# A change to a kernel

A Trainium2 kernel in raw Bass. Each change is traced through the code before it is run; then its result is given, and at the end why.

## The inputs

From the reference program:

~~~python
D_MODEL = 1024
BATCH = 1
SEQ = 512
DEPTH = 1
N_MIXERS = 4
N_SSD_LAYERS = (DEPTH + N_MIXERS - 1) // N_MIXERS
N_GLA_LAYERS = (DEPTH + N_MIXERS - 2) // N_MIXERS
N_RWKV_LAYERS = (DEPTH + N_MIXERS - 3) // N_MIXERS
N_S5_LAYERS = (DEPTH + N_MIXERS - 4) // N_MIXERS
DEEPNORM_ALPHA = (2 * DEPTH) ** 0.25
DEEPNORM_BETA = (8 * DEPTH) ** -0.25
LN_EPS = 1e-5
RMS_EPS = 1e-5
SSD_D_INNER = 2 * D_MODEL
SSD_HEAD_DIM = 64
SSD_N_HEADS = SSD_D_INNER // SSD_HEAD_DIM
SSD_N_GROUPS = 4
SSD_D_STATE = 128
SSD_CONV = 4
SSD_CHUNK = 64
SSD_CONV_DIM = SSD_D_INNER + 2 * SSD_N_GROUPS * SSD_D_STATE
SSD_IN_DIM = SSD_D_INNER + SSD_CONV_DIM + SSD_N_HEADS
GLA_N_HEADS = 4
GLA_D_K = D_MODEL // 2
GLA_D_V = D_MODEL
GLA_GATE_RANK = 16
GLA_TAU = 16.0
GLA_CHUNK = 64
GLA_IN_DIM = 2 * GLA_D_K + 2 * GLA_D_V + GLA_GATE_RANK
RWKV_HEAD_DIM = 64
RWKV_N_HEADS = D_MODEL // RWKV_HEAD_DIM
RWKV_DECAY_LORA = 64
RWKV_A_LORA = 64
RWKV_GATE_LORA = 160
RWKV_GN_EPS = 64e-5
TOP_K = 2
~~~

The reference program's inputs, by name, type and shape:

~~~text
x: float32 [1, 512, 1024]
c: float32 [1, 1024]
ada_w: float32 [1, 1024, 6144]
ada_b: float32 [1, 6144]
ln1_g: float32 [1, 1024]
ln1_b: float32 [1, 1024]
ln2_g: float32 [1, 1024]
ln2_b: float32 [1, 1024]
ssd_w_in: float32 [1, 1024, 5152]
ssd_conv_w: float32 [1, 4, 3072]
ssd_conv_b: float32 [1, 3072]
ssd_dt_bias: float32 [1, 32]
ssd_a_log: float32 [1, 32]
ssd_d: float32 [1, 32]
ssd_norm_g: float32 [1, 2048]
ssd_w_out: float32 [1, 2048, 1024]
gla_w_in: float32 [0, 1024, 3088]
gla_w_gate: float32 [0, 16, 512]
gla_b_gate: float32 [0, 512]
gla_norm_g: float32 [0, 1024]
gla_w_out: float32 [0, 1024, 1024]
rwkv_mu: float32 [0, 6, 1024]
rwkv_w_in: float32 [0, 3, 1024, 1024]
rwkv_w0: float32 [0, 1024]
rwkv_w_w1: float32 [0, 1024, 64]
rwkv_w_w2: float32 [0, 64, 1024]
rwkv_a0: float32 [0, 1024]
rwkv_w_a1: float32 [0, 1024, 64]
rwkv_w_a2: float32 [0, 64, 1024]
rwkv_w_g1: float32 [0, 1024, 160]
rwkv_w_g2: float32 [0, 160, 1024]
rwkv_k_k: float32 [0, 1024]
rwkv_k_a: float32 [0, 1024]
rwkv_r_k: float32 [0, 16, 64]
rwkv_gn_g: float32 [0, 1024]
rwkv_gn_b: float32 [0, 1024]
rwkv_w_out: float32 [0, 1024, 1024]
s5_w_in: float32 [0, 1024, 1024]
s5_a_re: float32 [0, 64, 64]
s5_a_im: float32 [0, 64, 64]
s5_log_dt: float32 [0, 64]
s5_b_re: float32 [0, 64, 64, 16]
s5_b_im: float32 [0, 64, 64, 16]
s5_c_re: float32 [0, 64, 16, 64]
s5_c_im: float32 [0, 64, 16, 64]
s5_d: float32 [0, 1024]
s5_w_glu: float32 [0, 1024, 2048]
s5_w_out: float32 [0, 1024, 1024]
moe_w_up: float32 [1, 16, 1024, 2048]
moe_w_down: float32 [1, 16, 1024, 1024]
router_w: float32 [1024, 16]
router_b: float32 [16]
~~~

## The kernel

This version passes the check below. Parts that the changes do not touch are left out, as marked.

~~~python
from contextlib import ExitStack
import numpy as np
import concourse.bass as bass
from concourse import mybir
F32 = mybir.dt.float32
F32R = mybir.dt.float32r
I32 = mybir.dt.int32
ALU = mybir.AluOpType
ACT = mybir.ActivationFunctionType
AX = mybir.AxisListType
ds = bass.ds
P = 128
D = 1024
T = 512
DC = D // P
TT = T // P
G = 4
HG = 8
HD = 64
NS = 128
DI = 2048
GW = DI // G
NTAP = 4
XBC = 2
NT = XBC + GW // P
# ... lines 26 to 33 left out
CONSTS = 16
# ... lines 35 to 37 left out
ROWS = 2 * T
BLOCKS = ROUNDS * E
def build(nc, x, c, ada_w, ada_b, ln1_g, ln1_b, ln2_g, ln2_b, w_in, conv_w, conv_b, dt_bias, a_log,
          d_skip, norm_g, w_out, w_up, w_down, router_w, router_b, out):
    ctx = ExitStack()
    with ctx:
        def space(stack, name, words, dtype):
            whole = stack.enter_context(nc.sbuf_tensor(name, [P, words], dtype))
            top = [0]
            def place(n, at=None):
                if at is None:
                    at = top[0]
                    top[0] += n
                assert at + n <= words, (name, at + n)
                return whole[:, at:at + n]
            place.top = top
# ... lines 54 to 60 stand in the diff
        before = place(P)
        iota = place(P)
        taps = place(120).rearrange("p (k j) -> p k j", k=5)
# ... lines 64 to 69 stand in the diff
        ccol = place(DC)
        cact = place(DC)
        onep = place(4)
        gmask = place(4)
        every8 = place(HG)
# ... lines 75 to 77 left out
        aneg = place(1)
        tok = place(TT * 96).rearrange("p (c s h) -> p c s h", c=TT, s=3)
        elast = place(HG * G * TT).rearrange("p (j n) -> p j n", j=HG)
        oacc = place(TT * D).rearrange("p (t n) -> p t n", t=TT)
# ... lines 82 to 88 left out
        both = place
        nblk_i = ctx.enter_context(nc.sbuf_tensor("nblk_i", [1, 2], I32))
        h2d = nc.dram_tensor("h2d", (T, D), F32).ap()
        ydram = nc.dram_tensor("ydram", (ROWS, D), F32).ap()
        half = ExitStack()
        place = space(half, "early", 8 * D, F32)
# ... lines 95 to 98 left out
        place = space(half, "raw", 2 * DC * D, F32)
# ... lines 100 to 102 left out
        place = space(half, "ssd_r", 2 * DC * T + 4 * D + 2 * 4 * T + G * T + HG, F32R)
        hin = place(2 * DC * T).rearrange("p (s k t) -> p s k t", s=2, k=DC)
        wsplit = place(4 * D).rearrange("p (u s n) -> p u s n", u=2, s=2)
        ysplit = place(2 * 4 * T).rearrange("p (s k t) -> p s k t", s=2, k=4)
        acg = place(G * T).rearrange("p (g t) -> p g t", g=G)
        every8r = place(HG)
        place = space(half, "ssd", 23724, F32)
# ... lines 110 to 115 left out
        yT = place(4 * T).rearrange("p (k t) -> p k t", k=4)
# ... lines 117 to 119 left out
        adaA = [a for k in range(4) for a in (place(2 * D, adaA_at + k * 2 * D), early[:, k, :])]
# ... lines 121 to 134 left out
        gtaps = place(5 * NT).rearrange("p (k j) -> p k j", k=5)
        gnd = place(8).rearrange("p (s j) -> p s j", s=2)
# ... lines 137 to 151 left out
        squares = [ebc[:, 0, :], ebc[:, 1, :]] + [mh[:, i].rearrange("p c t -> p (c t)") for i in range(2)]
        accA = place(2 * D, state_at)
        wdt = place(DC * 32, m_at).rearrange("p (k n) -> p k n", k=DC)
        dtsplit = [ysplit[:, part, 0, 0:DC * 32].rearrange("p (k n) -> p k n", k=DC) for part in range(2)]
        rows = place(2 * P, m_at + 256).rearrange("p (s n) -> p s n", s=2)
        dtv = [place(T, m_at + 512 * (i + 1)) for i in range(5)]
        stk = place(T, m_at + 512 * 6)
        half.close()
        half = ExitStack()
        place = space(half, "moe", 21000, F32)
# ... lines 162 to 169 left out
        place.top[0] = ring_at + 14 * D
# ... lines 171 to 196 left out
        place = space(half, "moe_r", 21200, F32R)
# ... lines 198 to 204 left out
        place = space(half, "moe_i", 2 * (BLOCKS + 2) + 2, I32)
# ... lines 206 to 209 left out
        ps = ctx.enter_context(nc.psum_tensor("ps", [P, 8, 512], F32))
        bank = lambda i: ps[:, i, :]
# ... lines 212 to 219 stand in the diff
        s_uh, s_ul, s_unit = sems("s_uh s_ul s_unit")
        s_cv0, s_tap, s_cv, s_silu, s_gtap, s_zc, s_zs = sems("s_cv0 s_tap s_cv s_silu s_gtap s_zc s_zs")
        s_cb, s_cbm, s_btr, s_btok, s_xtr, s_xdt, s_xw, s_gc = sems("s_cb s_cbm s_btr s_btok s_xtr s_xdt s_xw s_gc")
        s_st, s_stu, s_stm = sems("s_st s_stu s_stm")
        s_abc, s_seg, s_dec, s_e, s_m, s_ch = sems("s_abc s_seg s_dec s_e s_m s_ch")
        s_y, s_y1, s_yz, s_sq, s_sqs, s_ms = sems("s_y s_y1 s_yz s_sq s_sqs s_ms")
        s_var, s_sqrt, s_rs, s_yh, s_yl = sems("s_var s_sqrt s_rs s_yh s_yl")
        s_out, s_oacc, s_adau, s_bc, s_bcu = sems("s_out s_oacc s_adau s_bc s_bcu")
        s_adap, s_modt, s_rwp, s_rws, s_rwc, s_wo, s_prex, s_xfa, s_xfd, s_diag = sems("s_adap s_modt s_rwp s_rws s_rwc s_wo s_prex s_xfa s_xfd s_diag")
        s_n, s_fold, s_var1, s_sd1, s_shift, s_nrm, s_sum, s_lasth, s_lastl, s_row, s_done = sems("s_n s_fold s_var1 s_sd1 s_shift s_nrm s_sum s_lasth s_lastl s_row s_done")
        ld_zero, s_first, s_h2f, s_x1p, s_pool = sems("ld_zero s_first s_h2f s_x1p s_pool")
        s_h2t, s_h2tc, s_lg, s_mx, s_ex, s_mask, s_pos, s_nblk = sems("s_h2t s_h2tc s_lg s_mx s_ex s_mask s_pos s_nblk")
        s_wh, s_wl, s_wu = sems("s_wh s_wl s_wu")
        s_tab, s_tabc, s_sel, s_idxp, s_idx, s_gix, s_six, s_ready = sems("s_tab s_tabc s_sel s_idxp s_idx s_gix s_six s_ready")
        s_gate0, ld_h2, ld_g, ld_sc = sems("s_gate0 ld_h2 ld_g ld_sc")
        s_xgt, s_xeh, s_xel, s_gate, s_hid, s_hp, s_hTh, s_hTl, s_ye = sems("s_xgt s_xeh s_xel s_gate s_hid s_hp s_hTh s_hTl s_ye")
# ... lines 236 to 242 left out
        mod_bank = lambda p: (0, 7)[p % 2]
# ... lines 244 to 252 left out
        def groups(run, body, last):
            with run.Fori(0, G - 1) as g:
                body(g)
            last(G - 1)
        ZU, XU, OU = ZT, NT, 4
# ... lines 258 to 269 left out
            return 16 * (MU // RING) * b + 16 * (i // RING)
        @block.sync
# ... lines 272 to 288 stand in the diff
                    sp.wait_ge(s_ul, u - 1)
                sp.dma_start(stage[:, slot, :].rearrange("p (k n) -> p k n", k=DC), w_v[:, :, ds(col, P)]).then_inc(ld_u[slot], 16)
            def load_x(g, i):
                load_tile(unit_x(g, i), i % 2, g * NS + (COL_B, COL_C)[i] if i < XBC else g * GW + (COL_X + (i - XBC) * P))
            for i in range(NT):
                load_x(0, i)
            wo_v = w_out.rearrange("l (g k p) n -> p (l g) k n", p=P, k=4)
            def ada_piece(g, k):
                sp.wait_ge(s_adau, DC * g + max(k, 1))
                sp.dma_start(ada[:, k % 2, :], adaA_v[:, k, ds(g * D + 2 * D, D)]).then_inc(ld_ada[k % 2], 16)
            def load_bias(g):
                sp.dma_start(modr[:, ds(g, 1), :].rearrange("p a n -> p (a n)"),
                             ada_b[0:1, ds(g * D + 2 * D, D)].broadcast_to([P, D])).then_inc(ld_bg, 16)
            def mod_piece(k):
                if k == 2:
                    sp.wait_ge(s_silu, NT * G)
                elif k == 3:
                    sp.wait_ge(s_y, 4 * G)
                elif k == 4:
                    sp.wait_ge(s_ms, G)
                sp.dma_start(pieces[k], adaA_v[:, k, ds((G - 1) * D + 2 * D, D)]).then_inc(ld_adaA[k], 16)
# ... lines 310 to 446 left out
        def _(pool):
# ... lines 448 to 455 left out
            sel_of(causal, ALU.is_ge, 0, [[1, P]], -1).then_inc(s_const, 1)
            sel_of(before, ALU.is_ge, -1, [[1, P]], -1).then_inc(s_const, 1)
            sel_of(ident, ALU.is_equal, 0, [[1, P]], -1).then_inc(s_const, 1)
            sel_of(gmask, ALU.is_ge, 0, [[-HG, G]], 1).then_inc(s_const, 1)
            sel_of(earlier, ALU.is_ge, -1, [[1, 4], [-1, 4]], 0).then_inc(s_const, 1)
            sel_of(later, ALU.is_ge, -1, [[-1, 4], [1, 4]], 0).then_inc(s_const, 1)
            pool.wait_ge(s_const, 10)
            pool.affine_select(out=gmask, in_=gmask, compare_op=ALU.is_ge, fill=0.0, base=HG - 1,
                               pattern=[[HG, G]], channel_multiplier=-1).then_inc(s_const, 1)
            pool.memset(halves[0:2, :], 1.0).then_inc(s_const, 1)
            pool.wait_ge(s_const, 14)
            pool.affine_select(out=halves[0:2, :], in_=halves[0:2, :], compare_op=ALU.is_ge, fill=0.0, base=0,
                               pattern=[[1, P]], channel_multiplier=-HD).then_inc(s_const, 1)
            pool.wait_ge(s_const, 15)
            pool.affine_select(out=halves[0:2, :], in_=halves[0:2, :], compare_op=ALU.is_ge, fill=0.0, base=HD - 1,
                               pattern=[[-1, P]], channel_multiplier=HD).then_inc(s_const, 1)
            def unit_low(u, slot, to=None):
                to = wsplit[:, slot] if to is None else to
                pool.wait_ge(s_uh, u + 1)
                pool.tensor_tensor(to[:, 1, :], stage[:, slot, :], to[:, 0, :].bitcast(F32), ALU.subtract).then_inc(s_ul, 1)
            pool.wait_ge(s_dth, 1)
            pool.tensor_tensor(dtsplit[1], wdt, dtsplit[0].bitcast(F32), ALU.subtract).then_inc(s_dtl, 1)
            for k in range(0, DC, 2):
                pool.wait_ge(s_hinh, k + 1)
                pool.tensor_tensor(hin[:, 1, k, :], hraw[:, k % 4, :], hin[:, 0, k, :].bitcast(F32), ALU.subtract).then_inc(s_hinl, 1)
# ... lines 481 to 493 stand in the diff
                    pool.wait_ge(s_y, 4 * g + (h - 4) // 2 + 1)
                pool.tensor_tensor(ch[:, h % 4, :], cT[:, P:], ebc[:, h % 2, P:], ALU.mult).then_inc(s_ch, 1)
            def turn(g, last):
                heads_after = {1: (0, 1), 2: (2,), 3: (3,), 4: (4, 5), 5: (6, 7)}
                for i in range(TU - (XU if last else 0)):
# ... lines 499 to 501 left out
                    if i == (5 if last else 7):
                        for q in (1, 2, 3):
                            pool.wait_ge(s_sq, 4 * g + q + 1)
                            if q > 1:
                                pool.wait_ge(s_sqs, 3 * g + q - 1)
                            pool.tensor_tensor(squares[0], squares[0], squares[q], ALU.add).then_inc(s_sqs, 1)
# ... lines 508 to 513 left out
            def gather(n):
                pool.wait_ge(s_idx, n + 1)
                pool.wait_ge(s_xgt, 2 * n)
                pool.tensor_copy(gix, idx[:, ds(n, 1), 0]).then_inc(s_gix, 1)
# ... lines 518 to 583 left out
        def _(act):
            act.sem_inc(s_e, 1)
            act.dma_start(rows[0:96, 0, :], conv_w.rearrange("a k (j p) -> (a k j) p", p=P)).then_inc(ld_small, 16)
            act.dma_start(rows[96:120, 0, :], conv_b.rearrange("a (j p) -> (a j) p", p=P)).then_inc(ld_small, 16)
# ... lines 588 to 593 stand in the diff
            act.dma_start(wdt, w_in.rearrange("l (k p) n -> p (l k) n", p=P)[:, :, COL_DT:COL_DT + 32]).then_inc(ld_wdt, 16)
            act.wait_ge(ld_c, 16)
            act.activation(cact, ccol, ACT.Silu).then_inc(s_cact, 1)
            def unit_high(u, slot, nth):
                act.wait_ge(ld_u[slot], 16 * nth)
                if not (isinstance(u, int) and u < 2):
                    act.wait_ge(s_unit, u - 1)
# ... lines 601 to 607 stand in the diff
                act.activation(hin[:, 0, k, :], hraw[:, k % 4, :], ACT.Identity).then_inc(s_hinh, 1)
                if k == 4:
# ... lines 610 to 612 left out
            act.activation(dtv[0][0:32], ps[0:32, 3, :], ACT.Identity, bias=dtb[0:32]).then_inc(s_prea, 1)
            act.wait_ge(s_pre, 1)
            act.activation(dtv[1][0:32], dtv[1][0:32], ACT.Exp, scale=-1.0).then_inc(s_prea, 1)
            act.wait_ge(s_pre, 2)
            act.activation(dtv[4][0:32], dtv[2][0:32], ACT.Ln).then_inc(s_prea, 1)
            def turn_unit(g, i):
                unit_high(TU * g + (XU + i), i % 2, TU // 2 * g + (XU // 2 + i // 2 + 1))
            def conv0(g, i):
                act.wait_ge(s_unit, unit_x(g, i) + 1)
                if i == 0:
                    act.wait_ge(s_gtap, 3 * g + 3)
                if i >= 2 or not (isinstance(g, int) and g == 0):
                    act.wait_ge(s_silu, NT * g + i - 1)
                act.activation(conv[:, i % 2, :], bank(i % 2), ACT.Identity, bias=gtaps[:, 4, i:i + 1],
                               scale=gtaps[:, 3, i:i + 1]).then_inc(s_cv0, 1)
            def silu(g, i):
                act.wait_ge(s_cv, NT * g + i + 1)
                to = bT if i == 0 else cT if i == 1 else xT[:, i - XBC, :]
                act.activation(to, conv[:, i % 2, :], ACT.Silu).then_inc(s_silu, 1)
            def zcopy(g, i):
                act.wait_ge(s_unit, unit_z(g, i) + 1)
                act.activation(yT[:, i, :], bank(i % 2), ACT.Identity).then_inc(s_zc, 1)
            def exps(g, h):
                act.wait_ge(s_seg, HG * g + h + 1)
                act.activation(seg[:, h % 2], seg[:, h % 2], ACT.Exp).then_inc(s_dec, 1)
                if h >= 2:
                    act.wait_ge(s_ch, HG * g + h - 1)
                act.activation(ebc[:, h % 2, :], bank(2 + h % 2), ACT.Exp).then_inc(s_e, 1)
            def square(g, q):
                act.wait_ge(s_yz, 4 * g + q + 1)
# ... lines 643 to 648 stand in the diff
                act.activation(btok, bank4(5), ACT.Identity).then_inc(s_btok, 1)
                act.wait_ge(s_yl, 4 * g + 1)
# ... lines 651 to 667 left out
                for j in range(2):
                    act.activation(yT[:, 2 * j:2 * j + 2, :], yT[:, 2 * j:2 * j + 2, :], ACT.Silu).then_inc(s_zs, 1)
# ... lines 670 to 674 left out
                if not last:
                    silu(g + 1, 0)
# ... lines 677 to 686 stand in the diff
                act.wait_ge(s_var, g + 2)
                act.activation(rstd4, rstd4, ACT.Sqrt).then_inc(s_sqrt, 1)
# ... lines 689 to 691 left out
                if last:
                    act.wait_ge(s_abc, HG * G)
                    for i in (6, 7):
                        act.wait_ge(ld_u[i % 2], 16 * (TU // 2 * g + (XU // 2 + i // 2 + 1)))
                        act.activation(wlate[i - 6][:, 0, :], stage[:, i % 2, :], ACT.Identity).then_inc(s_uh, 1)
                else:
# ... lines 698 to 701 left out
                    silu(g + 1, 4)
                    silu(g + 1, 5)
# ... lines 704 to 718 stand in the diff
            conv0(0, 4)
            turn_unit(0, 0)
# ... lines 721 to 725 left out
            act.activation(elast, elast, ACT.Exp).then_inc(s_el, 1)
            groups(act, lambda g: turn(g, False), lambda g: turn(g, True))
            def half_rows(h):
# ... lines 729 to 731 left out
                act.activation(preT[h % 4], bank4(turn_bank(h)), ACT.Identity).then_inc(s_h2tc, 1)
# ... lines 733 to 735 left out
            def fold_diagonals():
                act.wait_ge(s_rwp, 1)
                act.wait_ge(s_yz, 4 * G)
                act.wait_ge(s_y, 4 * G)
# ... lines 740 to 826 left out
            act.activation(lnr, lnr, ACT.Identity, scale=ALPHA).then_inc(s_fold, 1)
# ... lines 828 to 837 left out
            act.activation(rows2[:, 0, :], yblk, ACT.Identity).then_inc(s_lasth, 1)
            for t in range(TT):
                act.wait_ge(s_var1, TT + t + 1)
                act.activation(rstd[:, t:t + 1], mv[:, t, 1:2], ACT.Sqrt, bias=epsc).then_inc(s_sd1, 1)
                if t < TT - 1:
                    act.wait_ge(s_shift, TT + t + 1)
                    act.activation(first[t], first[t], ACT.Identity, scale=rstd[:, t:t + 1]).then_inc(s_nrm, 1)
        @block.vector
# ... lines 846 to 868 stand in the diff
                half = column_half(accA, n)
                dve.scalar_tensor_tensor(half, column_half(adaA[DC - 1], n), cact[:, DC - 1:DC], half, ALU.mult, ALU.add).then_inc(s_adaA, 1)
            modcol = lambda k, a: modc[:, 4 * (k // 2) + 2 * a + k % 2:4 * (k // 2) + 2 * a + k % 2 + 1]
            def hin_low(k):
                dve.wait_ge(s_hinh, k + 1)
                dve.tensor_tensor(hin[:, 1, k, :], hraw[:, k % 4, :], hin[:, 0, k, :].bitcast(F32), ALU.subtract).then_inc(s_hinv, 1)
            for k in range(DC):
# ... lines 876 to 883 stand in the diff
                dve.tensor_scalar(hraw[:, k % 4, :], bank(x_bank(k)), modcol(k, 1), modcol(k, 0),
                                  ALU.mult, ALU.add).then_inc(s_hraw, 1)
# ... lines 886 to 896 stand in the diff
                    s = NTAP - 1 - k
                    if n:
                        dve.wait_ge(s_tap, 2 * (NT * g + i) + n)
                    op = dve.scalar_tensor_tensor(conv[:, i % 2, s:], ps[:, i % 2, 0:T - s], gtaps[:, k, i:i + 1],
                                                  conv[:, i % 2, s:], ALU.mult, ALU.add)
                    op.then_inc(s_cv if n == 2 else s_tap, 1)
            def seg_head(g, h):
                dve.wait_ge(s_abc, HG * g + h + 1)
                if h >= 2:
                    dve.wait_ge(s_m, HG * g + h - 1)
                for k in range(TT):
                    a = gtok[:, k, 0, h:h + 1]
                    op = dve.tensor_scalar(seg[:, h % 2, k, :], ps[:, 2 + h % 2, k * P:(k + 1) * P], a, a, ALU.min, ALU.subtract)
                op.then_inc(s_seg, 1)
            def mix_head(g, h):
                dve.wait_ge(s_dec, HG * g + h + 1)
                if h == 0:
                    dve.wait_ge(s_cbm, g + 1)
# ... lines 915 to 917 left out
            def ada_piece(g, k):
                dve.wait_ge(ld_ada[k % 2], 16 * (4 * g + k // 2 + 1 + k % 2))
                if k == 0:
                    dve.tensor_scalar(acc, ada[:, 0, :], cact[:, 0:1], None, ALU.mult).then_inc(s_adau, 1)
# ... lines 922 to 959 left out
            def residual(n, t):
# ... lines 961 to 965 left out
                dve.wait_ge(s_oacc, 8 * (G - 1) + i + 2)
# ... lines 967 to 972 left out
            def skip(g, q):
# ... lines 974 to 977 left out
                dve.scalar_tensor_tensor(yt, xT[:, q, :], gnd[:, 1, q:q + 1], bank(6 + q % 2), ALU.mult, ALU.add).then_inc(s_y1, 1)
            def gate(g, q):
                yt = seg[:, q % 2].rearrange("p c t -> p (c t)")
# ... lines 981 to 986 stand in the diff
                dve.tensor_copy(gnd[:, 1, :], dskip[:, ds(4 * g, 4)]).then_inc(s_gc, 1)
                dve.wait_ge(s_gc, 4 * g + 3)
                dve.wait_ge(s_cb, g + 1)
                dve.tensor_tensor(cbm, bank4(4), causal.unsqueeze(1).broadcast_to([P, TT, P]), ALU.mult).then_inc(s_cbm, 1)
                for k in range(TT):
                    dve.wait_ge(s_xtr, TT * g + k + 1)
                    src = bank(x_banks[k]).rearrange("p (h n) -> p h n", h=HG)
                    col = lambda n: gtok[:, k, n, :].unsqueeze(2).broadcast_to([P, HG, HD])
                    dve.tensor_tensor(xdt[:, k, :].rearrange("p (h n) -> p h n", h=HG), src, col(1), ALU.mult).then_inc(s_xdt, 1)
                    if k < 3:
                        dve.tensor_tensor(xw[:, k, :].rearrange("p (h n) -> p h n", h=HG), src, col(2), ALU.mult).then_inc(s_xw, 1)
                dve.wait_ge(s_el, 1)
                dve.tensor_copy(gel, elast[:, :, ds(TT * g, TT)]).then_inc(s_gc, 1)
                dve.wait_ge(s_gc, 4 * g + 4)
                for h in range(HG):
# ... lines 1002 to 1006 left out
                if not last:
                    xbc_taps(g + 1)
                dve.wait_ge(s_m, HG * g + HG - 1)
                skip(g, 0)
                mix_head(g, HG - 1)
                dve.wait_ge(s_m, HG * g + HG)
# ... lines 1013 to 1015 left out
                if not last:
                    xbc_tile(g + 1, 0)
                    xbc_tile(g + 1, 1)
                skip(g, 2)
                gate(g, 2)
# ... lines 1021 to 1028 stand in the diff
                dve.wait_ge(s_ms, g + 1)
                dve.tensor_scalar(rstd4, ps[:, 4, 0:TT], 1.0 / GW, EPS, ALU.mult, ALU.add).then_inc(s_var, 1)
                if not last:
                    xbc_tile(g + 1, 3)
# ... lines 1033 to 1035 left out
                dve.reciprocal(rstd4, rstd4).then_inc(s_rs, 1)
                if not last:
                    xbc_tile(g + 1, 4)
                    ada_piece(g, 2)
                    ada_piece(g, 3)
                    xbc_tile(g + 1, 5)
# ... lines 1042 to 1044 left out
                if last:
                    router_weights()
                    dve.wait_ge(ld_x, 32 * TT)
# ... lines 1048 to 1052 left out
                for n in range(0 if last else 2):
                    for t in range(TT):
# ... lines 1055 to 1058 left out
                        if n == 0 and t == 0:
                            dve.wait_ge(ld_zero, 32)
                        o = oacc[:, t, n * 512:(n + 1) * 512]
                        dve.scalar_tensor_tensor(o, bank(out_bank(t)), rstd4[:, t:t + 1], o, ALU.mult, ALU.add).then_inc(s_oacc, 1)
                        if n and t in (1, 2):
                            gate_row(g, t - 1, t - 1)
# ... lines 1065 to 1073 stand in the diff
                pre[0] += 1
                op.then_inc(s_pre, 1)
                dve.wait_ge(s_pre, pre[0])
            step(dve.scalar_tensor_tensor(ev, v, -1.0, v, ALU.mult, ALU.max))
            dve.wait_ge(s_prea, 3)
# ... lines 1079 to 1091 stand in the diff
            dve.tensor_copy(stk[32:64], v)
            for k in range(TT):
                op = dve.tensor_tensor_scan(stk[0:32, k * P:(k + 1) * P], ones[0:32, :],
                                            cv[:, k * P:(k + 1) * P], 0.0, ALU.mult, ALU.add)
# ... lines 1096 to 1115 stand in the diff
            dve.tensor_copy(elast, ps[:, 4, 0:P].rearrange("p (j n) -> p j n", j=HG)).then_inc(s_tok, 1)
            xbc_tile(0, 5)
            dve.wait_ge(s_tok, 2)
            groups(dve, lambda g: turn(g, False), lambda g: turn(g, True))
            def scale(t):
                dve.wait_ge(s_sd1, t + 1)
                link(dve.reciprocal(rstd[:, t:t + 1], rstd[:, t:t + 1]))
# ... lines 1123 to 1128 left out
            def low(b, i):
                dve.wait_ge(s_wh, moe_unit(b, i) + 1)
                dve.tensor_tensor(wr[:, part_slot(i), 1, :], ring[i % RING], wr[:, part_slot(i), 0, :].bitcast(F32), ALU.subtract).then_inc(s_wl, 1)
# ... lines 1132 to 1307 left out
            def finish(t):
# ... lines 1309 to 1312 left out
                dve.reciprocal(rstd[:, t:t + 1], rstd[:, t:t + 1]).then_inc(s_shift, 1)
# ... lines 1314 to 1318 left out
            dve.wait_ge(ld_ln, 16 * 4)
# ... lines 1320 to 1325 left out
        def _(pe):
            mm = nc.tensor.matmul
            pe.wait_ge(s_const, CONSTS)
            def x_chunk(k):
# ... lines 1330 to 1356 stand in the diff
                return wsplit[:, slot, 0, :].rearrange("p (k n) -> p k n", k=k), wsplit[:, slot, 1, :].rearrange("p (k n) -> p k n", k=k)
            def tile(u, slot, to):
                pe.wait_ge(s_ul, u + 1)
                wh, wl = parts(slot, DC, P)
                for k in range(DC):
                    mm(to, wh[:, k, :], hin[:, 0, k, :], start=(k == 0), stop=False)
                    mm(to, wh[:, k, :], hin[:, 1, k, :], start=False, stop=False)
                    op = mm(to, wl[:, k, :], hin[:, 0, k, :], start=False, stop=(k == DC - 1))
                op.then_inc(s_unit, 1)
            def xbc_tile(g, i):
                if i >= 2:
                    pe.wait_ge(s_cv, NT * g + i - 1)
                elif not isinstance(g, int):
                    pe.wait_ge(s_zc, ZT * (g - 1) + i + 3)
                tile(unit_x(g, i), i % 2, bank(i % 2))
# ... lines 1372 to 1381 left out
            for k in range(DC):
                pe.wait_ge(s_hinv if k % 2 else s_hinl, k // 2 + 1)
                mm(ps[0:32, 3, :], dtsplit[0][:, k, :], hin[:, 0, k, :], start=(k == 0), stop=False)
# ... lines 1385 to 1401 stand in the diff
                mm(bank(2 + h % 2), every8r[:, h:h + 1].broadcast_to([P, P]),
                   acg[:, ds(g, 1), :].rearrange("p a t -> p (a t)"), start=True, stop=True).then_inc(s_abc, 1)
            def state_sum(g, k):
# ... lines 1405 to 1409 left out
                mm(bank(5), btok[:, k, :], xw[:, k, :], start=True, stop=True).then_inc(s_st, 1)
            def y_pair(g, q):
                pe.wait_ge(s_m, HG * g + 2 * q + 2)
                pe.wait_ge(s_ch, HG * g + 2 * q + 2)
# ... lines 1414 to 1426 left out
            def mod_piece(k):
                pe.wait_ge(ld_adaA[k], 16 * 2)
                for n in range(2):
                    op = mm(bank(2 + n), cact[:, k:k + 1].broadcast_to([P, P]), pieces[k][:, n * 512:(n + 1) * 512], start=(k == 0), stop=(k == DC - 1))
                    if k == DC - 1:
                        op.then_inc(s_bc, 1)
                if k < DC - 1:
                    op.then_inc(s_adap, 1)
            def project(n, t):
                i = n * TT + t
                if i == 0:
                    pe.wait_ge(s_zc, ZT * G)
                elif i == 2:
                    pe.wait_ge(s_var, G + 1)
                elif i >= 3:
                    pe.wait_ge(s_oacc, 8 * (G - 1) + 1 + i - 2)
                for kk in range(2):
                    if t == 0:
                        pe.wait_ge(s_ul, unit_o(G - 1, 2 * n + kk, True) + 1)
# ... lines 1446 to 1451 stand in the diff
                        mm(bank(wo_bank(i)), yh, wl, start=False, stop=False)
                        op = mm(bank(wo_bank(i)), yl, wh, start=False, stop=(k == 3))
                op.then_inc(s_wo, 1)
            def half_turned(h):
# ... lines 1456 to 1459 left out
                for k in range(4):
                    op = nc.tensor.transpose(ps[:, turn_bank(h), k * P:(k + 1) * P], xt[:, t, n * 512 + k * P:n * 512 + (k + 1) * P], ident)
                op.then_inc(s_h2t, 1)
            def half_logits(h):
# ... lines 1464 to 1467 left out
                for k in range(4):
                    op = mm(ps[:, 5, t * E:(t + 1) * E], preT[h % 4][:, k, :], rwc[:, 4 * n + k, :], start=(h == 0 and k == 0), stop=(h == 2 * TT - 1 and k == 3))
                op.then_inc(s_lg, 1)
            def fold_row(i):
                if i == 3:
                    pe.wait_ge(s_fold, 1)
                else:
                    pe.wait_ge(s_oacc, 8 * (G - 1) + 1 + (7, 6, 8)[i])
                pe.wait_ge(s_diag, i // 2 + 1)
                n = i % 2
                mm(bank(fold_bank[i]), ones, diag[i // 2][:, 4 * n:4 * n + 4, :].rearrange("p k n -> p (k n)"), start=True, stop=True).then_inc(s_rws, 1)
            def last_projection():
                pe.wait_ge(s_bcu, 2 * (G - 1) + 1)
                for a in range(2):
                    for k in range(DC):
                        r = (a * DC + k) * 32
# ... lines 1484 to 1493 stand in the diff
                project(0, 2)
                half_turned(0)
                project(0, 3)
                half_turned(1)
                project(1, 0)
                half_logits(0)
                half_turned(2)
                project(1, 1)
                half_logits(1)
                half_turned(3)
                project(1, 2)
                half_logits(2)
                half_turned(4)
                project(1, 3)
                half_logits(3)
                half_turned(5)
                half_logits(4)
                half_turned(6)
                half_logits(5)
                fold_row(0)
                fold_row(1)
                half_turned(7)
                half_logits(6)
                half_logits(7)
                fold_row(2)
                fold_row(3)
# ... lines 1520 to 1524 left out
            def turn(g, last):
# ... lines 1526 to 1562 left out
                if not last:
                    xbc_tile(g + 1, 0)
                    xbc_tile(g + 1, 1)
                if last:
                    last_projection()
# ... lines 1568 to 1588 stand in the diff
                    if q == 0:
                        pe.wait_ge(s_e, HG * g + HG + 1)
                    wh, wl = parts(q % 2, 2, 512)
                    for t in range(TT):
# ... lines 1593 to 1595 left out
                        for k2 in range(2):
                            k = 2 * kk + k2
                            mm(bank(out_bank(t)), ysplit[:, 0, k, tt], wh[:, k2, :], start=(k == 0), stop=False)
                            mm(bank(out_bank(t)), ysplit[:, 0, k, tt], wl[:, k2, :], start=False, stop=False)
                            op = mm(bank(out_bank(t)), ysplit[:, 1, k, tt], wh[:, k2, :], start=False, stop=(k == 3))
# ... lines 1601 to 1611 left out
            mm(ps[:, 7, 0:TT * E], before, mask.rearrange("p t e -> p (t e)"), start=False, stop=True).then_inc(s_pos, 1)
# ... lines 1613 to 1794 left out
~~~

## The check

Each version is built for the chip and then run in the instruction-level simulator with its race detector on. The run must end, and the outputs must be finite and agree with the reference within bounds. A version can fail by a data race, a semaphore race, a deadlock, NaN or inf, wrong values, a read of memory that it has not written, or a refusal by the build. The simulator fills memory that was never written with NaN and refuses most reads of bytes that still belong to an earlier tile. The race detector takes semaphore waits and drains, with what follows from them, as order. Queue order serves between TensorE's matmuls and transposes, except in the row-tile case below; on another engine it does not order a compute instruction's write after an earlier compute instruction's read, whatever the distance. It also counts as data races, when nothing orders them, two engines on one PSUM bank and 32-partition quadrant, reads included; two matmuls from different row tiles of one tiling mode into one bank and quadrant; and two Pool instructions in which different Q7 cores both read or both write the same 16 partitions, the cores being counted from each operand's start partition. A wait on an engine's compute instruction covers its earlier compute instructions. Most reads of SBUF or PSUM bytes last written under another tensor's name are refused, padding included.

## Change 1, to the kernel above

~~~diff
--- before.py
+++ after.py
@@ -54,7 +54,7 @@
             return place
         def sem(name):
             return ctx.enter_context(nc.semaphore(name))
-        place = space(ctx, "both", 10174 + TT, F32)
+        place = space(ctx, "both", 10190 + TT, F32)
         ident = place(P)
         ones = place(P)
         causal = place(P)
@@ -64,6 +64,7 @@
         normg32 = place(32)
         normg, ln1gc, ln1bc = normg32[:, 0:16], normg32[:, 16:24], normg32[:, 24:32]
         modc = place(2 * DC)
+        modb = place(2 * DC)
         rowa, rowb = modc[:, 0:DC], modc[:, DC:]
         sums2 = place(2 * E).rearrange("p (a e) -> p a e", a=2)
         dskip = place(16)
@@ -212,8 +213,8 @@
         bank4 = lambda i: ps[:, i, :].rearrange("p (c t) -> p c t", c=4)
         def sems(names):
             return [sem(n) for n in names.split()]
-        ld_c, ld_small, ld_x, ld_wdt, ld_b0, ld_bg, ld_ln, ld_r, ld_out = sems("ld_c ld_small ld_x ld_wdt ld_b0 ld_bg ld_ln ld_r ld_out")
-        s_const, s_cact, s_acc0, s_adaA, s_modp, s_rowp, s_rowc = sems("s_const s_cact s_acc0 s_adaA s_modp s_rowp s_rowc")
+        ld_c, ld_small, ld_x, ld_wdt, ld_bg, ld_ln, ld_r, ld_out = sems("ld_c ld_small ld_x ld_wdt ld_bg ld_ln ld_r ld_out")
+        s_const, s_cact, s_adaA, s_modp, s_rowp, s_rowc = sems("s_const s_cact s_adaA s_modp s_rowp s_rowc")
         s_xtp, s_hraw, s_hinh, s_hinl, s_hinv = sems("s_xtp s_hraw s_hinh s_hinl s_hinv")
         s_dth, s_dtl, s_dtp, s_dtv, s_pre, s_prea = sems("s_dth s_dtl s_dtp s_dtv s_pre s_prea")
         s_tokp, s_tok, s_el = sems("s_tokp s_tok s_el")
@@ -272,17 +273,15 @@
         def _(sp):
             sp.dma_start(ccol, c.rearrange("a (p k) -> p (a k)", k=DC)).then_inc(ld_c, 16)
             adaA_v = ada_w.rearrange("l (p k) n -> p (l k) n", k=DC)
-            for t in range(TT):
-                sp.dma_start(oacc[:, t, :], x[0, t * P:(t + 1) * P, :]).then_inc(ld_x, 16)
             for k in range(DC):
+                if k == DC - 2:
+                    for t in range(TT):
+                        sp.dma_start(oacc[:, t, :], x[0, t * P:(t + 1) * P, :]).then_inc(ld_x, 16)
                 if k < DC - 1:
                     sp.dma_start(adaA[k], adaA_v[:, k, 0:2 * D]).then_inc(ld_adaA[k], 16)
                 else:
                     for n in range(2):
                         sp.dma_start(column_half(adaA[k], n), column_half(adaA_v[:, k, 0:2 * D], n)).then_inc((ld_adaA[k], ld_ada[1])[n], 16)
-                if k == 0:
-                    sp.wait_ge(s_acc0, 2)
-                    sp.dma_start(accA[0:1, :], ada_b[0:1, 0:2 * D]).then_inc(ld_b0, 16)
             w_v = w_in.rearrange("l (k p) n -> p (l k) n", p=P)
             def load_tile(u, slot, col):
                 if not (isinstance(u, int) and u < 2):
@@ -481,13 +480,10 @@
                 if k == 4:
                     unit_low(0, 0)
             unit_low(1, 1)
+            pool.wait_ge(s_xtp, DC)
+            pool.memset(oacc, 0.0).then_inc(s_const, 1)
             for i in range(2, XU):
                 unit_low(i, i % 2)
-            pool.wait_ge(s_xtp, DC)
-            pool.memset(oacc, 0.0).then_inc(s_const, 1)
-            pool.wait_ge(s_const, CONSTS + 1)
-            for a in range(2):
-                pool.dma_start(ydram.rearrange("(a t p) n -> p a t n", a=2, p=P)[:, a], oacc).then_inc(ld_zero, 16)
             def decayed_c(g, h):
                 pool.wait_ge(s_e, HG * g + h + 2)
                 if h >= 4:
@@ -588,6 +584,7 @@
             act.dma_start(rows[0:16, 1, :], norm_g.rearrange("a (j p) -> (a j) p", p=P)).then_inc(ld_small, 16)
             act.dma_start(rows[16:24, 1, :], ln1_g.rearrange("a (j p) -> (a j) p", p=P)).then_inc(ld_small, 16)
             act.dma_start(rows[24:32, 1, :], ln1_b.rearrange("a (j p) -> (a j) p", p=P)).then_inc(ld_small, 16)
+            act.dma_start(rows[32:48, 1, :], ada_b[:, 0:2 * D].rearrange("a (j p) -> (a j) p", p=P)).then_inc(ld_small, 16)
             act.dma_start(dsrow[0:2, :], d_skip.rearrange("a (j two) -> two (a j)", two=2)).then_inc(ld_small, 16)
             act.dma_start(dtb[0:32, :], dt_bias.rearrange("a h -> h a")).then_inc(ld_small, 16)
             act.dma_start(aneg[0:32, :], a_log.rearrange("a h -> h a")).then_inc(ld_small, 16)
@@ -601,7 +598,7 @@
                 act.activation(wsplit[:, slot, 0, :], stage[:, slot, :], ACT.Identity).then_inc(s_uh, 1)
             act.wait_ge(ld_wdt, 16)
             act.activation(dtsplit[0], wdt, ACT.Identity).then_inc(s_dth, 1)
-            act.wait_ge(ld_small, 16 * 8)
+            act.wait_ge(ld_small, 16 * 9)
             act.activation(aneg[0:32, :], aneg[0:32, :], ACT.Exp).then_inc(s_prea, 1)
             for k in range(DC):
                 act.wait_ge(s_hraw, k + 1)
@@ -643,6 +640,8 @@
                 if q == 0:
                     act.wait_ge(s_ch, HG * g + HG)
                 act.activation(squares[q], yT[:, q, :], ACT.Square).then_inc(s_sq, 1)
+            def y_high(g, q):
+                act.activation(ysplit[:, 0, q, :], yT[:, q, :], ACT.Identity, scale=gnd[:, 0, q:q + 1]).then_inc(s_yh, 1)
             def turn(g, last):
                 turn_unit(g, 1)
                 act.wait_ge(s_btr, g + 1)
@@ -677,10 +676,15 @@
                     conv0(g + 1, 1)
                     turn_unit(g, 7)
                     silu(g + 1, 1)
+                if last:
+                    y_high(g, 0)
+                    y_high(g, 1)
                 square(g, 2)
+                if last:
+                    y_high(g, 2)
                 square(g, 3)
-                for q in range(4):
-                    act.activation(ysplit[:, 0, q, :], yT[:, q, :], ACT.Identity, scale=gnd[:, 0, q:q + 1]).then_inc(s_yh, 1)
+                for q in range(3 if last else 0, 4):
+                    y_high(g, q)
                 if not last:
                     conv0(g + 1, 2)
                     turn_unit(g, 8)
@@ -704,15 +708,26 @@
                     turn_unit(g, 12)
                     turn_unit(g, 13)
                     turn_unit(g + 1, 0)
+            act.wait_ge(s_prea, 4)
+            act.wait_ge(s_pre, 3)
+            act.activation(dtv[2][0:32], dtv[4][0:32], ACT.Exp, scale=-1.0).then_inc(s_prea, 1)
             for i in range(2):
                 conv0(0, i)
                 unit_high(i + 2, i % 2, 2)
+            act.wait_ge(s_const, CONSTS + 1)
+            for a in range(2):
+                act.dma_start(ydram.rearrange("(a t p) n -> p a t n", a=2, p=P)[:, a], oacc).then_inc(ld_zero, 16)
+            act.wait_ge(s_pre, 8)
+            act.activation(ysplit[0:32, 0, 1, :], stk[0:32], ACT.Identity).then_inc(s_prea, 1)
+            act.wait_ge(s_pre, 9)
+            act.activation(dtv[1][0:32], dtv[1][0:32], ACT.Exp).then_inc(s_prea, 1)
             silu(0, 0)
             silu(0, 1)
             conv0(0, 2)
             unit_high(4, 0, 3)
-            act.wait_ge(s_pre, 10)
-            act.activation(dtv[1][0:32], dtv[1][0:32], ACT.Exp).then_inc(s_prea, 1)
+            act.wait_ge(s_dtv, 4)
+            for g in range(G):
+                act.activation(acg[0:64, g, :], ysplit[0:64, 0, 1, :].bitcast(F32), ACT.Identity, scale=gmask[0:64, g:g + 1]).then_inc(s_prea, 1)
             conv0(0, 3)
             unit_high(5, 1, 3)
             silu(0, 2)
@@ -846,23 +861,38 @@
         def _(dve):
             for s in (s_oacc, s_var, s_stu, s_adau, s_yl, s_bcu, s_ye):
                 dve.sem_inc(s, 1)
-            dve.memset(accA, 0.0).then_inc(s_acc0, 1)
-            dve.wait_ge(s_acc0, 1)
-            dve.memset(accA[32:33, D:2 * D], 1.0).then_inc(s_acc0, 1)
-            dve.memset(acg.bitcast(F32), 0.0)
-            dve.wait_ge(s_cact, 1)
-            dve.wait_ge(ld_b0, 16)
-            dve.wait_ge(s_rowp, 3)
-            dve.tensor_copy(taps, ps[:, 0, 0:120].rearrange("p (k j) -> p k j", k=5)).then_inc(s_rowc, 1)
-            dve.tensor_copy(normg32, ps[:, 0, 128:160]).then_inc(s_rowc, 1)
-            dve.tensor_copy(dskip, ps[:, 0, 192:208]).then_inc(s_rowc, 1)
+            def xbc_taps(g):
+                dve.tensor_copy(gtaps[:, :, 0:1], taps[:, :, ds(g + 16, 1)]).then_inc(s_gtap, 1)
+                dve.tensor_copy(gtaps[:, :, 1:2], taps[:, :, ds(g + 20, 1)]).then_inc(s_gtap, 1)
+                dve.tensor_copy(gtaps[:, :, 2:NT], taps[:, :, ds(4 * g, 4)]).then_inc(s_gtap, 1)
+                dve.wait_ge(s_gtap, 3 * g + 3)
+            dve.memset(acg.bitcast(F32), 0.0).then_inc(s_rowc, 1)
             dve.wait_ge(s_const, CONSTS)
             dve.tensor_copy(gmask[32:64, :], gmask[0:32, :]).then_inc(s_rowc, 1)
+            dve.tensor_reduce(every8, ident.rearrange("p (a j) -> p j a", j=HG), AX.X, ALU.add).then_inc(s_rowc, 1)
+            dve.wait_ge(s_rowc, 3)
+            dve.tensor_copy(every8r, every8).then_inc(s_rowc, 1)
+            dve.wait_ge(s_cact, 1)
             for k in range(DC - 1):
                 dve.wait_ge(ld_adaA[k], 16)
-                if k:
+                if k == 0:
+                    dve.tensor_scalar(accA, adaA[0], cact[:, 0:1], None, ALU.mult).then_inc(s_adaA, 1)
+                else:
                     dve.wait_ge(s_adaA, k)
-                dve.scalar_tensor_tensor(accA, adaA[k], cact[:, k:k + 1], accA, ALU.mult, ALU.add).then_inc(s_adaA, 1)
+                    dve.scalar_tensor_tensor(accA, adaA[k], cact[:, k:k + 1], accA, ALU.mult, ALU.add).then_inc(s_adaA, 1)
+                if k == DC - 3:
+                    pairs4 = lambda a: a.rearrange("p (q r) -> p q r", q=4)
+                    own = modb.rearrange("p (q a r) -> p a q r", q=4, a=2)
+                    dve.wait_ge(s_rowp, 3)
+                    dve.tensor_copy(taps, ps[:, 0, 0:120].rearrange("p (k j) -> p k j", k=5)).then_inc(s_rowc, 1)
+                    dve.tensor_copy(normg32, ps[:, 0, 128:160]).then_inc(s_rowc, 1)
+                    dve.tensor_copy(dskip, ps[:, 0, 192:208]).then_inc(s_rowc, 1)
+                    dve.tensor_copy(own[:, 0], pairs4(ps[:, 0, 160:168])).then_inc(s_rowc, 1)
+                    dve.tensor_scalar(own[:, 1], pairs4(ps[:, 0, 168:176]), 1.0, None, ALU.add).then_inc(s_rowc, 1)
+                    dve.wait_ge(s_rowc, 9)
+                    xbc_taps(0)
+                    dve.wait_ge(s_prea, 1)
+                    dve.tensor_scalar(aneg[0:32, :], aneg[0:32, :], -1.0, None, ALU.mult).then_inc(s_dtv, 1)
             dve.wait_ge(s_adaA, DC - 1)
             for n in range(2):
                 dve.wait_ge((ld_adaA[DC - 1], ld_ada[1])[n], 16)
@@ -876,8 +906,8 @@
                 p = k // 2
                 if k % 2 == 0:
                     dve.wait_ge(s_modp, p + 1)
-                    dve.tensor_copy(modc[:, 4 * p:4 * p + 4], ps[:, mod_bank(p), 160 + 4 * p:164 + 4 * p]).then_inc(s_rowc, 1)
-                    dve.wait_ge(s_rowc, 4 + p + 1)
+                    dve.tensor_tensor(modc[:, 4 * p:4 * p + 4], ps[:, mod_bank(p), 224 + 4 * p:228 + 4 * p], modb[:, 4 * p:4 * p + 4], ALU.add).then_inc(s_rowc, 1)
+                    dve.wait_ge(s_rowc, 9 + p + 1)
                 dve.wait_ge(s_xtp, k + 1)
                 if k >= 4:
                     dve.wait_ge(s_hinv if k % 2 else s_hinl, k // 2 - 1)
@@ -886,11 +916,6 @@
                 if k >= 2 and k % 2 == 0:
                     hin_low(k - 1)
             hin_low(DC - 1)
-            def xbc_taps(g):
-                dve.tensor_copy(gtaps[:, :, 0:1], taps[:, :, ds(g + 16, 1)]).then_inc(s_gtap, 1)
-                dve.tensor_copy(gtaps[:, :, 1:2], taps[:, :, ds(g + 20, 1)]).then_inc(s_gtap, 1)
-                dve.tensor_copy(gtaps[:, :, 2:NT], taps[:, :, ds(4 * g, 4)]).then_inc(s_gtap, 1)
-                dve.wait_ge(s_gtap, 3 * g + 3)
             def xbc_tile(g, i):
                 dve.wait_ge(s_cv0, NT * g + i + 1)
                 for n, k in enumerate((2, 1, 0)):
@@ -981,6 +1006,9 @@
                 dve.wait_ge(s_zs, 2 * g + q // 2 + 1)
                 dve.wait_ge(s_y1, 4 * g + q + 1)
                 dve.tensor_tensor(yT[:, q, :], yt, yT[:, q, :], ALU.mult).then_inc(s_yz, 1)
+            def y_low(g, q):
+                dve.wait_ge(s_yh, 4 * g + q + 1)
+                dve.scalar_tensor_tensor(ysplit[:, 1, q, :], yT[:, q, :], gnd[:, 0, q:q + 1], ysplit[:, 0, q, :].bitcast(F32), ALU.mult, ALU.subtract).then_inc(s_yl, 1)
             def turn(g, last):
                 dve.tensor_copy(gtok, tok[:, :, :, ds(HG * g, HG)]).then_inc(s_gc, 1)
                 dve.tensor_copy(gnd[:, 0, :], normg[:, ds(4 * g, 4)]).then_inc(s_gc, 1)
@@ -1021,8 +1049,7 @@
                 skip(g, 3)
                 gate(g, 3)
                 for q in range(4):
-                    dve.wait_ge(s_yh, 4 * g + q + 1)
-                    dve.scalar_tensor_tensor(ysplit[:, 1, q, :], yT[:, q, :], gnd[:, 0, q:q + 1], ysplit[:, 0, q, :].bitcast(F32), ALU.mult, ALU.subtract).then_inc(s_yl, 1)
+                    y_low(g, q)
                 if not last:
                     xbc_tile(g + 1, 2)
                 dve.wait_ge(s_oacc, 8 * g + 1)
@@ -1065,9 +1092,7 @@
                     if n == 0:
                         ada_piece(g, 6)
                         ada_piece(g, 7)
-            xbc_taps(0)
             dve.wait_ge(s_prea, 2)
-            dve.tensor_scalar(aneg[0:32, :], aneg[0:32, :], -1.0, None, ALU.mult).then_inc(s_dtv, 1)
             v, ev, uv, cv, lv = (a[0:32] for a in dtv)
             pre = [0]
             def step(op):
@@ -1079,13 +1104,11 @@
             step(dve.tensor_scalar(uv, ev, 1.0, None, ALU.add))
             step(dve.tensor_scalar(cv, uv, -1.0, None, ALU.add))
             step(dve.tensor_tensor(cv, ev, cv, ALU.subtract))
-            dve.wait_ge(s_prea, 4)
-            step(dve.reciprocal(uv, uv))
             xbc_tile(0, 0)
+            dve.wait_ge(s_prea, 5)
             step(dve.tensor_tensor(cv, cv, uv, ALU.mult))
             step(dve.tensor_tensor(cv, cv, lv, ALU.add))
             step(dve.scalar_tensor_tensor(v, v, 0.0, cv, ALU.max, ALU.add))
-            xbc_tile(0, 1)
             dve.wait_ge(s_dtv, 1)
             dve.tensor_scalar(cv, v, aneg[0:32, :], None, ALU.mult).then_inc(s_dtv, 1)
             dve.wait_ge(s_dtv, 2)
@@ -1096,20 +1119,13 @@
             step(op)
             acum3 = stk[0:32].rearrange("p (c t) -> p c t", t=P)
             step(dve.tensor_tensor(ev.rearrange("p (c t) -> p c t", t=P), acum3[:, :, P - 1:P].broadcast_to([32, TT, P]), acum3, ALU.subtract))
+            dve.wait_ge(s_prea, 6)
+            dve.tensor_tensor(ysplit[32:64, 0, 1, :], stk[0:32], ysplit[0:32, 0, 1, :].bitcast(F32), ALU.subtract).then_inc(s_dtv, 2)
+            xbc_tile(0, 1)
+            dve.wait_ge(s_prea, 7)
+            step(dve.tensor_tensor(stk[64:96], ev, v, ALU.mult))
             xbc_tile(0, 2)
-            split = ysplit[0:64, 0, 1, :]
-            dve.tensor_copy(split[0:32], stk[0:32]).then_inc(s_dtv, 1)
-            dve.wait_ge(s_dtv, 3)
-            dve.tensor_tensor(split[32:64], stk[0:32], split[0:32].bitcast(F32), ALU.subtract).then_inc(s_dtv, 1)
-            dve.wait_ge(s_dtv, 4)
-            for g in range(G):
-                dve.tensor_scalar(acg[0:64, g, :], split.bitcast(F32), gmask[0:64, g:g + 1], None, ALU.mult).then_inc(s_dtv, 1)
-            dve.tensor_reduce(every8, ident.rearrange("p (a j) -> p j a", j=HG), AX.X, ALU.add).then_inc(s_dtv, 1)
-            dve.wait_ge(s_dtv, 5 + G)
-            dve.tensor_copy(every8r, every8).then_inc(s_dtv, 1)
             xbc_tile(0, 3)
-            dve.wait_ge(s_prea, 5)
-            step(dve.tensor_tensor(stk[64:96], ev, v, ALU.mult))
             xbc_tile(0, 4)
             dve.wait_ge(s_tokp, 2)
             dve.tensor_copy(tok, ps[:, 5, 0:TT * 96].rearrange("p (c s h) -> p c s h", c=TT, s=3)).then_inc(s_tok, 1)
@@ -1330,27 +1346,27 @@
                 for t in range(TT):
                     op = nc.tensor.transpose(ps[:, x_bank(k), t * P:(t + 1) * P], oacc[:, t, k * P:(k + 1) * P], ident)
                 op.then_inc(s_xtp, 1)
-            pe.wait_ge(ld_small, 16 * 8)
+            pe.wait_ge(ld_small, 16 * 9)
             nc.tensor.transpose(ps[:, 0, 0:120], rows[0:120, 0, :], ident[0:120, 0:120]).then_inc(s_rowp, 1)
-            nc.tensor.transpose(ps[:, 0, 128:160], rows[0:32, 1, :], ident[0:32, 0:32]).then_inc(s_rowp, 1)
+            nc.tensor.transpose(ps[:, 0, 128:176], rows[0:48, 1, :], ident[0:48, 0:48]).then_inc(s_rowp, 1)
             mm(ps[:, 0, 192:208], halves[0:2, :], dsrow[0:2, :], start=True, stop=True).then_inc(s_rowp, 1)
             pe.wait_ge(ld_x, 16 * TT)
             for k in range(6):
                 x_chunk(k)
-            pe.wait_ge(s_rowc, 3)
+            pe.wait_ge(s_rowc, 9)
             for p in range(4):
                 if p == 0:
                     pe.wait_ge(s_adaA, DC)
                 elif p >= 2:
                     pe.wait_ge(s_adaA, DC + 1)
-                    pe.wait_ge(s_rowc, 4 + p - 1)
+                    pe.wait_ge(s_rowc, 9 + p - 1)
                 if p == 3:
                     for k in (6, 7):
                         pe.wait_ge(s_hraw, k - 5)
                         x_chunk(k)
                 for a in range(2):
                     for k in (2 * p, 2 * p + 1):
-                        col, j = 160 + 2 * a + k + 2 * p, a * DC + k
+                        col, j = 224 + 2 * a + k + 2 * p, a * DC + k
                         op = mm(ps[:, mod_bank(p), col:col + 1], accA[:, j * P:(j + 1) * P], ones[:, 0:1], start=True, stop=True)
                 op.then_inc(s_modp, 1)
             def parts(slot, k, n):
@@ -1385,17 +1401,19 @@
                 mm(ps[0:32, 3, :], dtsplit[0][:, k, :], hin[:, 1, k, :], start=False, stop=False)
                 op = mm(ps[0:32, 3, :], dtsplit[1][:, k, :], hin[:, 0, k, :], start=False, stop=(k == DC - 1))
             op.then_inc(s_dtp, 1)
-            for i in range(NT):
+            for i in range(NT - 1):
                 xbc_tile(0, i)
-            pe.wait_ge(s_dtv, 6 + G)
+            pe.wait_ge(s_prea, 7 + G)
+            pe.wait_ge(s_rowc, 4)
             acl = acg.rearrange("p g (c t) -> p (g c) t", t=P)
             for j in range(HG):
                 op = mm(ps[:, 4, j * 16:(j + 1) * 16], every8r[:, j:j + 1].broadcast_to([P, P]), acl[:, :, P - 1], start=True, stop=True)
             op.then_inc(s_tokp, 1)
-            pe.wait_ge(s_pre, 11)
+            pe.wait_ge(s_pre, 10)
             for k in range(TT):
                 op = nc.tensor.transpose(ps[:, 5, k * 96:(k + 1) * 96], stk[0:96, k * P:(k + 1) * P], ident[0:96, 0:96])
             op.then_inc(s_tokp, 1)
+            xbc_tile(0, NT - 1)
             def acum_rows(g, h):
                 if h >= 2:
                     pe.wait_ge(s_e, HG * g + h - 1 + 1)
@@ -1446,6 +1464,8 @@
                     part = wlast[2 * n + kk]
                     for k2 in range(2):
                         k = 2 * kk + k2
+                        if i == 0:
+                            pe.wait_ge(s_yl, 4 * (G - 1) + 2 + k)
                         wh, wl = (part[:, s, k2 * 512:(k2 + 1) * 512] for s in range(2))
                         yh, yl = (ysplit[:, s, k, t * P:(t + 1) * P] for s in range(2))
                         mm(bank(wo_bank(i)), yh, wh, start=(k == 0), stop=False)
@@ -1484,10 +1504,16 @@
                         op = nc.tensor.transpose(ps[:, 5, r:r + 32], modr[0:32, 1 + a, k * P:(k + 1) * P], ident[0:32, 0:32])
                 op.then_inc(s_modt, 1)
                 pe.wait_ge(s_e, HG * G + 1)
-                for k in range(2):
-                    mod_piece(k)
+                mod_piece(0)
+            def square_sums(g):
+                pe.wait_ge(s_cbm, g + 1)
+                pe.wait_ge(s_sqs, 3 * g + 3)
+                for t in range(TT):
+                    op = mm(ps[:, 4, t:t + 1], squares[0][:, t * P:(t + 1) * P], ones[:, 0:1], start=True, stop=True)
+                op.then_inc(s_ms, 1)
             def last_tiles():
                 project(0, 0)
+                square_sums(G - 1)
                 project(0, 1)
                 pe.wait_ge(s_rwp, 1)
                 mm(ps[:, 5, 0:2 * DC * E], ones, rwpb.rearrange("p a k e -> p (a k e)"), start=True, stop=True).then_inc(s_rws, 1)
@@ -1568,21 +1594,18 @@
                 y_pair(g, 2)
                 y_pair(g, 3)
                 if last:
+                    mod_piece(1)
                     mod_piece(2)
                 if not last:
                     xbc_tile(g + 1, 2)
                     xbc_tile(g + 1, 3)
-                pe.wait_ge(s_cbm, g + 1)
-                pe.wait_ge(s_sqs, 3 * g + 3)
-                for t in range(TT):
-                    op = mm(ps[:, 4, t:t + 1], squares[0][:, t * P:(t + 1) * P], ones[:, 0:1], start=True, stop=True)
-                op.then_inc(s_ms, 1)
-                if not last:
+                if last:
+                    last_tiles()
+                else:
+                    square_sums(g)
                     for i in range(4, NT):
                         xbc_tile(g + 1, i)
-                pe.wait_ge(s_yl, 4 * g + 5)
-                if last:
-                    last_tiles()
+                    pe.wait_ge(s_yl, 4 * g + 5)
                 for q in range(0 if last else OU):
                     n, kk = q // 2, q % 2
                     pe.wait_ge(s_ul, unit_o(g, q, last) + 1)
~~~

### Trace

1. Inventory, in diff order.
- `both` grows 16 words for `modb`. `ld_b0` and `s_acc0` go.
- SP issues the x loads at k == 6 and drops the bias load.
- Pool clears `oacc` before units 2 to 5; the `ydram` zeroing moves to ACT.
- ACT gains an `ada_b` load (`ld_small` 9), `y_high`, an Exp for the reciprocal, the high split and the four `acg` writes.
- DVE reorders its start, adds the bias through `modb`, and renumbers `s_rowc`, `s_pre`, `s_dtv`.
- PE renumbers waits, puts the dt sums before x tile 5, and places the last square sums after `project(0, 0)`.

2. Space. The moe side is at least 10194 + 21000 + 21200 = 52394 words, or 209576 bytes. The usable space of about 208 KiB (as the Trainium skill's SBUF page gives it) leaves about 3,200 bytes; `moe_i` and `nblk_i` must fit there. `BLOCKS` is not printed, but the growth is only 64 bytes. No overflow is visible.

3. Is `ld_small` right? ACT issues conv_w, conv_b, norm_g, ln1_g, ln1_b, ada_b, d_skip, dt_bias and a_log: nine, matching 16 * 9. Rows 0:48 of `rows[:, 1]` are all written (16 + 8 + 8 + 16), so the transpose into bank 0 columns 128:176 reads nothing unwritten. Columns 192:208 and 224:240 do not meet it.

4. Bias layout. `ada_b` block j lands in column 160 + j. `own[:, 0]` at (q, r) is `modb` 4q + r and takes column 160 + 2q + r, which is k = 2q + r. `own[:, 1]` is 4q + 2 + r and takes 168 + k, plus 1.0. The matmul column is 224 + 2a + k + 2p, that is 224 + 4p + 2a + r, and `modcol` reads 4p + 2a + r. They agree, and the removed 1.0 row in `accA` is replaced. The add has one PSUM operand, which VectorE allows.

5. `s_rowc` by hand: acg memset 1, gmask 2, reduce 3, every8r 4, taps 5, normg 6, dskip 7, own 8 and 9, then modc 10 to 13. The reduce is waited for with 3. PE waits for 9 before it writes bank 0 again; p = 2 waits 9 + 1 = 10, the read of p = 0, and p = 3 waits 11. DVE waits 9 + p + 1. All agree.

6. `accA`: k = 0 now writes it whole; k = 1 waits `s_adaA` 1, and k = 6 waits 6. Seven increments precede the halves, which give DC and DC + 1 as PE expects. No memset is needed.

7. Does the early `xbc_taps(0)` at k == 5 land on live bytes? `gtaps` lies in the `ssd` space, where `adaA[0]`, `[2]`, `[4]`, `[6]` are placed by offset from `adaA_at`. Of these, only `adaA[6]`, at `adaA_at + 3 * 2 * D`, is still loading; `adaA[7]` is in `early`. `adaA_at` and lines 121 to 134 are left out, so the distance cannot be formed. Printed lines show no overlap; this remains open.

8. `every8r` and `acg` are written early too. In `ssd_r`, hin takes 8192 words, wsplit 4096, ysplit 4096, so acg starts at word 16384. If `early` (8192) shares its base, as the size suggests, it ends before `acg`.

9. dt chain. `s_pre`: ev 1, uv 2, cv 3 and 4, product 5, sum 6, v 7, scan 8, ev difference 9, stk 10. `s_prea`: aneg 1, copy 2, Exp 3, Ln 4, reciprocal 5, high 6, Exp 7, acg 8 to 11.
- ACT writes `dtv[2]` after `s_prea` 4 (its own Ln read) and `s_pre` 3 (DVE's last uv read). DVE reads it after 5. exp(-ln u) is 1/u up to a small error on a correction term.
- High half: ACT waits 8. DVE waits `s_prea` 6 for the low half, both inputs on partitions 0:32.
- In-place Exp waits 9; DVE multiplies after 7.

10. `s_dtv`: aneg 1, cv 2, low half +2 gives 4. ACT's `wait_ge(s_dtv, 4)` is met by that instruction only, whose completion covers the acg memset and the gmask copy, and through DVE's wait on 6 the high half. The increment of 2 is unusual: the Trainium skill gives 1 for compute semaphores, as a key constraint. Nothing printed shows that the builder refuses 2. PE's `7 + G` is 11, the last acg write.

11. Deadlock at the start? ACT reaches `s_pre` 8 after conv0 0 and 1. DVE needs `s_cv0` 1 and `s_prea` 5, both earlier on ACT, and reaches `s_pre` 9 before waiting for 6. `silu(0, 1)` needs `xbc_tile(0, 1)`, run after the low half. PE tiles 2, 3, 4 wait `s_cv` 1, 2, 3. PE then waits for 11 and 10; DVE sets 10 before `xbc_tile(0, 2)`. DVE waits `s_tokp` 2 before tile 5, which PE computes after. No cycle closes.

12. Zeroing. Pool waits `s_xtp` DC, then clears `oacc`; chunks 6 and 7 need `s_hraw` 1 and 2, which do not hang on later Pool work. ACT waits CONSTS + 1 before both DMAs, and DVE's first `oacc` update waits `ld_zero` 32, the full two completions. Reads of the zeros are therefore protected.

13. Last turn. `y_high` 0 and 1 follow squares 0 and 1, whose `s_yz` waits show yT ready; `s_yz` follows `s_y`, which on PE comes after the previous group's reads of ysplit. Square 2 precedes `y_high` 2, square 3 precedes 3, so `s_yh` stays in q order. `s_yl` starts at 1, so the value for q is 4g + 2 + q, exactly the wait in `project(0, 0)`.

14. Does `project(0, 0)` before the sums race or hang? Its first wait follows gate 3 on DVE, so skips of banks 6 and 7 are over. Pool's square sums need ACT squares, not the projection. `project(0, 2)` waits `s_var` G + 1, after bank 4 is read. SP's `mod_piece(4)` waits `s_ms`, now later; whether weight loads for output units 4 and 5 queue behind it is left out. `mod_piece` 0, 1, 2 keep their order in banks 2 and 3, after `s_e` HG * G + 1.

15. Weighing: no printed line gives a fault. Open are the place of `gtaps` beside `adaA[6]`, the increment of 2, and SP's order around `s_ms`. The riskiest new access is ACT's write of `acg`, closed by `act.wait_ge(s_dtv, 4)`. The forecast is a pass, with a data race on `gtaps` as the likeliest alternative.

Verdict before the run: it passes the check (chance of passing: 79 in 100).

### Result

The version passed the check.

## Why change 1 passed

A near version deadlocked:

~~~text
DeadlockException: Deadlock detected!
simulate(): machine quiescent with 8 timeline(s) still parked — deadlock:
  Core 0: PL waits for ACT, ACT waits for PL.
  The program has branches, so an instruction said to be still to come may never run.
  Core 0: PL is stuck at I-622 (TensorTensor, kernel.py:474): s_uh (Sem128) is 4 and must be >= 5. ACT I-1080 (Activation, kernel.py:598) would add 1, but comes 10 instructions after I-1065, where ACT is stuck; 23 more instructions would add to it.
  Core 0: ACT is stuck at I-1065 (DMACopy, kernel.py:719): s_const (Sem108) is 16 and must be >= 17. PL I-626 (Memset, kernel.py:486) would add 1, but comes 2 instructions after I-622, where PL is stuck.
[cut]
~~~

From that version to this one:

~~~diff
--- before.py
+++ after.py
@@ -481,8 +481,8 @@
                     unit_low(0, 0)
             unit_low(1, 1)
+            pool.wait_ge(s_xtp, DC)
+            pool.memset(oacc, 0.0).then_inc(s_const, 1)
             for i in range(2, XU):
                 unit_low(i, i % 2)
-            pool.wait_ge(s_xtp, DC)
-            pool.memset(oacc, 0.0).then_inc(s_const, 1)
             def decayed_c(g, h):
                 pool.wait_ge(s_e, HG * g + h + 2)
~~~

The fragile place is ACT's new `act.wait_ge(s_const, CONSTS + 1)`. It stands before the `ydram` DMAs, after `unit_high(2, ...)` and `unit_high(3, ...)`, and before `unit_high(4, 0, 3)`. Only Pool's `pool.memset(oacc, 0.0)` raises `s_const` from 16 to 17.

What keeps it right is that Pool issues this memset before `for i in range(2, XU)`. Pool's earlier units 0 and 1 need only `s_uh` 1 and 2. The memset waits `s_xtp` DC; PE's last chunks need `s_hraw` 1 and 2, which come before any of ACT's later work.

The near version had the memset after that loop. `unit_low(4, ...)` waits `s_uh` 5, and the increment comes from `unit_high(4, 0, 3)`, behind the `s_const` wait. The message shows this cycle: Pool I-622 sees `s_uh` at 4, ACT I-1065 sees `s_const` at 16, Pool's memset I-626 comes after I-622, and ACT's I-1080 after I-1065.

The starting kernel also put the memset after the loop, but there Pool itself waited for `CONSTS + 1` and issued the DMAs, so ACT never waited on it. The rule is read from the code and message: an engine cannot pass a wait whose increment stands behind an instruction needing its own later work. The simulator's pass settles nothing about the chip.

The trace in hindsight. The forecast was right. One detail is false: step 14 says that the first wait of `project(0, 0)` follows gate 3, but `pe.wait_ge(s_zc, ZT * G)` and an `s_ul` wait come first, and it is the `s_yl` wait after them that follows gate 3; the step's conclusion stands, since every matmul of `project(0, 0)` comes after that wait. Step 12 comes nearest the deciding place: it has the memset wait for `s_xtp` DC and finds that the chunks "do not hang on later Pool work". It never sets ACT's `s_const` wait against `unit_high(4, 0, 3)`, and step 11, while looking for a deadlock, omits that wait, so the cycle was avoided without being examined.

Steps 7, 8, 13 and 14 lean on left-out lines: `adaA_at`, the base of the spaces, the place of squares 0 and 1, and SP's order around `s_ms`. The pass settles, for this checker, the race doubt on `gtaps`, the `s_dtv` increment of 2, the space and the `s_ms` order.

To carry over. When a DMA moves to another engine's queue together with the wait for its source, check that the producer stands ahead of every instruction that needs work queued behind that new wait.
